# A change to a kernel

A Trainium2 kernel in raw Bass. Each change is traced through the code before it is run; then its result is given, and at the end why.

## The inputs

From the reference program:

~~~python
D_MODEL = 1024
BATCH = 1
SEQ = 1024
DEPTH = 2
CHUNK = 64
Q_BLOCK = 128
CONV_K = 4
EPS = 1e-6
GLA_HEADS = 4
GLA_DK = 64
GLA_DV = 128
GLA_QK = GLA_HEADS * GLA_DK
GLA_WIDTH = GLA_HEADS * GLA_DV
GLA_GATE_RANK = 16
GLA_GATE_TEMP = 16.0
DIFF_HEADS = 4
DIFF_DH = 64
DIFF_DV = 2 * DIFF_DH
DIFF_QK = DIFF_HEADS * 2 * DIFF_DH
DIFF_WIDTH = DIFF_HEADS * DIFF_DV
MIX_WIDTH = GLA_WIDTH + DIFF_WIDTH
GLA_CONV_WIDTH = 2 * GLA_QK + GLA_WIDTH
SPLIT_SIZES = (GLA_QK, GLA_QK, GLA_WIDTH, GLA_GATE_RANK, GLA_WIDTH,
               DIFF_QK, DIFF_QK, DIFF_WIDTH, DIFF_WIDTH)
IN_WIDTH = 2 * GLA_QK + 2 * GLA_WIDTH + GLA_GATE_RANK + 2 * DIFF_QK + 2 * DIFF_WIDTH
DEPTH_2 = 1
MLA_HEADS = 8
MLA_Q_LORA = 256
MLA_KV_LORA = 128
MLA_NOPE_DIM = 64
MLA_ROPE_DIM = 32
MLA_V_DIM = 64
ROPE_THETA = 10000.0
SC_DIM = 256
SC_WIDTH = 3
SSD_HEADS = 4
SSD_HEAD_DIM = 64
SSD_GROUPS = 2
SSD_STATE = 128
SSD_CONV_WIDTH = 4
SSD_CHUNK = 128
FFN_DIM = 2816
FFN_CONV_WIDTH = 3
NORM_EPS = 1e-6
def setup_inputs(seed=0):
    out = dict(first_inputs(seed))
    for name, value in second_inputs(seed + 1).items():
        if name != "x":
            out[name + "_2"] = value
    return out
def setup_inputs(seed=0):
    import zlib
    import numpy as np
    out = dict(_drawn_inputs(seed))
    spreads = {}
    factors = {'norm_g': 5.982,
     'b_gk': 8.0,
     'gla_norm_g': 8.0,
     'qn_g': 8.0,
     'kn_g': 8.0,
     'lam_q1': 5.635,
     'lam_k1': 4.347,
     'lam_q2': 4.485,
     'lam_k2': 5.793,
     'diff_norm_g': 8.0,
     'norm_mix_post_2': 28.408,
     'norm_ffn_pre_2': 20.184,
     'norm_ffn_post_2': 40.248,
     'mla_q_norm_2': 8.0,
     'mla_kv_norm_2': 8.0,
     'ssd_conv_b_2': 25.193,
     'ssd_d_2': 62.608,
     'ssd_norm_2': 37.64,
     'ffn_conv_b_2': 19.897,
     'ssd_dt_bias_2': 8.0,
     'ssd_a_log_2': 5.022}
    for name, (base, spread) in spreads.items():
        noise = np.random.default_rng([zlib.crc32(name.encode()), seed]).standard_normal(out[name].shape)
        drawn = base * np.exp(spread * noise) if base else spread * noise
        out[name] = __import__('jax').numpy.asarray(drawn.astype(out[name].dtype))
    for name, factor in factors.items():
        out[name] = (out[name] * factor).astype(out[name].dtype)
    return out
~~~

## The kernel

This version passes the check below. Parts that the changes do not touch are left out, as marked.

~~~python
import math
from contextlib import ExitStack
import concourse.bass as bass
from concourse import mybir
F32 = mybir.dt.float32
F32R = mybir.dt.float32r
BF16 = mybir.dt.bfloat16
I32 = mybir.dt.int32
ACT = mybir.ActivationFunctionType
ALU = mybir.AluOpType
AX_X = mybir.AxisListType.X
P = 128
S = 1024
D = 1024
NT = S // P
# ... lines 16 to 19 left out
BIG = 1e30
# ... lines 21 to 24 left out
GLA_H, GLA_DK, GLA_DV, RANK = 4, 64, 128, 16
GLA_QK, GLA_W = GLA_H * GLA_DK, GLA_H * GLA_DV
DIFF_H, DIFF_DH, DIFF_DV = 4, 64, 128
DIFF_W = DIFF_H * DIFF_DV
# ... lines 29 to 32 left out
MLA_H, NOPE, ROPE, VD = 8, 64, 32, 64
# ... lines 34 to 36 left out
SSD_H, SSD_P, SSD_N, SSD_DIM = 4, 64, 128, 256
# ... lines 38 to 47 left out
class Count:
    def __init__(self, eng, sem):
        self.eng, self.sem, self.n = eng, sem, 0
    def mark(self, ins):
        ins.then_inc(self.sem, 1)
        self.n += 1
        return self.n
    def settle(self):
        self.eng.wait_ge(self.sem, self.n)
class Machine:
    pass
def semaphores(nc, ctx, m, stage, names):
    out = [ctx.enter_context(nc.semaphore(f"{stage}_{n}")) for n in names.split()]
    m.used.extend(out)
    return out
def build_constants(nc, m):
    with ExitStack() as ctx:
        (filled,) = semaphores(nc, ctx, m, "const", "filled")
        block = ctx.enter_context(nc.Block())
        @block.gpsimd
        def _(pool):
            step = Count(pool, filled)
            for t, v in ((m.ident, 0.0), (m.identb, 0.0), (m.ones, 1.0), (m.tri_up, 1.0), (m.tri_low, 1.0),
                         (m.mask_causal, 0.0), (m.mask_decay, 0.0), (m.eps, EPS)):
                step.mark(pool.memset(t[:, :], v))
            step.settle()
            for t in (m.ident, m.identb):
                step.mark(pool.affine_select(out=t[:, :], in_=t[:, :], compare_op=ALU.not_equal, fill=1.0, base=0,
                                             pattern=[[-1, P]], channel_multiplier=1))
            step.mark(pool.affine_select(out=m.tri_up[:, :], in_=m.tri_up[:, :], compare_op=ALU.is_ge, fill=0.0,
                                         base=0, pattern=[[1, P]], channel_multiplier=-1))
            step.mark(pool.affine_select(out=m.tri_low[:, :], in_=m.tri_low[:, :], compare_op=ALU.is_gt, fill=0.0,
                                         base=0, pattern=[[-1, P]], channel_multiplier=1))
            step.mark(pool.affine_select(out=m.mask_causal[:, :], in_=m.mask_causal[:, :], compare_op=ALU.is_ge,
                                         fill=-BIG, base=0, pattern=[[-1, P]], channel_multiplier=1))
            step.mark(pool.affine_select(out=m.mask_decay[:, :], in_=m.mask_decay[:, :], compare_op=ALU.is_ge,
                                         fill=-BIG, base=0, pattern=[[1, P]], channel_multiplier=-1))
def build_chunk_constants(nc, m):
    with ExitStack() as ctx:
        (filled,) = semaphores(nc, ctx, m, "cconst", "filled")
        block = ctx.enter_context(nc.Block())
# ... lines 89 to 101 stand in the diff
            step.mark(pool.memset(m.suffix16[64:128, 0:64], 0.0))
class Columns:
    def __init__(self, nc, ctx, m, stage, groups, extra, bank):
        self.nc, self.m, self.groups, self.extra, self.bank = nc, m, groups, extra, bank
        self.s_zero, self.s_rows, self.s_turned, self.s_cols, self.s_extra = semaphores(
            nc, ctx, m, stage, "zero rows turned cols extra")
        self.buf = ctx.enter_context(nc.sbuf_tensor(f"{stage}_rows", [P, len(groups), P], F32))
    def zero(self, pool):
        pool.memset(self.buf[:, :, :], 0.0).then_inc(self.s_zero, 1)
    def load(self, queue):
        for dst, src in self.extra:
            queue.dma_start(dst, src, allow_slow_non_contiguous=True).then_inc(self.s_extra, 16)
        queue.wait_ge(self.s_zero, 1)
        for k, (rows, _) in enumerate(self.groups):
            for r, c, w, o, src in rows:
                queue.dma_start(self.buf[r:r + c, k, o:o + w], src).then_inc(self.s_rows, 16)
    def turn(self, pe):
        pe.wait_ge(self.s_rows, 16 * sum(len(rows) for rows, _ in self.groups))
        for k in range(len(self.groups)):
            mm = self.nc.tensor.transpose(self.m.ps[:, self.bank, P * k:P * k + P], self.buf[:, k, :],
                                          self.m.ident[:, :])
        mm.then_inc(self.s_turned, 1)
    def empty(self, dve):
        dve.wait_ge(self.s_turned, 1)
        for k, (_, cols) in enumerate(self.groups):
            self.nc.vector.tensor_copy(cols, self.m.ps[:, self.bank, P * k:P * k + cols.shape[1]]).then_inc(
                self.s_cols, 1)
# ... lines 129 to 132 left out
class FirstWeights:
    N = 2
    def __init__(self, nc, ctx, m, stage, jobs, pieces=1):
        self.nc, self.m = nc, m
        self.s_raw, self.s_hi, self.s_lo = semaphores(nc, ctx, m, stage, "wraw whi wlo")
        self.raw = ctx.enter_context(nc.sbuf_tensor(f"{stage}_wraw", [P, KC * WCOLS // pieces], F32))
        self.parts = []
        for t, job in enumerate(jobs[:self.N]):
            n = job.chunks // pieces
            for k in range(pieces):
                part = Job(job.tag, [src[:, n * k:n * k + n, :] for src in job.srcs], n, job.cols, job.kind)
                self.parts.append((t, part, n * k * job.cols))
    def load(self, sp, only=None):
        for n, (_, part, _) in enumerate(self.parts):
# ... lines 147 to 150 left out
    def high(self, act, n):
        t, part, e = self.parts[n]
        w = part.chunks * part.cols
        act.wait_ge(self.s_raw, sum(16 * len(p.srcs) for _, p, _ in self.parts[:n + 1]))
        self.nc.scalar.activation(self.m.w_hi[:, t, e:e + w], self.raw[:, 0:w], ACT.Copy).then_inc(self.s_hi, 1)
    def low(self, eng, only=None):
        for n, (t, part, e) in enumerate(self.parts):
# ... lines 158 to 163 left out
class LayerStart:
    def __init__(self, nc, ctx, m, rows, lam_rows, lam_src, w_ada):
        self.nc, self.m, self.w_ada, self.lam = nc, m, w_ada, lam_rows
        (self.s_mod, self.s_acc, self.s_prod, self.s_sum, self.s_col, self.s_exp, self.s_own, self.s_gain,
         *self.s_raw) = semaphores(nc, ctx, m, "ada", "mod acc prod sum col exp own gain raw0 raw1 raw2 raw3")
        self.cols = Columns(nc, ctx, m, "lcols", [(rows, m.cols[:, 0:m.N_COLS])],
                            [(lam_rows[:, k, :], src) for k, src in enumerate(lam_src)], bank=7)
        def sb(name, shape):
            return ctx.enter_context(nc.sbuf_tensor("ada_" + name, shape, F32))
# ... lines 173 to 208 left out
    def scalars(self, dve):
        nc, m = self.nc, self.m
        self.own = Count(dve, self.s_own)
# ... lines 212 to 217 left out
        for k in range(2):
            nc.vector.tensor_reduce(self.dot[:, k:k + 1], self.lprod[:, k, :], AX_X, ALU.add).then_inc(self.s_sum, 1)
# ... lines 220 to 223 left out
        nc, m, own, t = self.nc, self.m, self.own, self.t
# ... lines 225 to 238 left out
    def diagonal(self, dve, b):
# ... lines 240 to 243 left out
        nc.vector.tensor_tensor(self.prod[:, :, :], m.ps[:, b, :].rearrange("p (c t) -> p c t", c=4),
                                m.ident[:, :].unsqueeze(1).to_broadcast([P, 4, P]), ALU.mult).then_inc(self.s_prod, 1)
        dve.wait_ge(self.s_prod, b + 1)
        nc.vector.tensor_reduce(self.mod[:, 4 * b:4 * b + 4], self.prod[:, :, :], AX_X, ALU.add).then_inc(
            self.s_col, 1)
    def gains(self, dve):
        nc, m, own = self.nc, self.m, self.own
# ... lines 251 to 258 left out
def stage_norm(nc, m, stage, x, gain, shift, next_jobs, xres=None, layer=None):
    with ExitStack() as ctx:
        s_act, s_r, s_xn, s_xna, s_turned, s_f, s_hi, s_lov, s_lop, s_keep = semaphores(
# ... lines 262 to 264 left out
        ssq = ctx.enter_context(nc.sbuf_tensor(f"{stage}_ssq", [P, NT], F32))
# ... lines 266 to 272 left out
        def part(t, u):
# ... lines 274 to 299 left out
        def _(act):
# ... lines 301 to 315 left out
            if start:
                own.settle()
                act.wait_ge(s_r, 2)
                for i in range(NT // 2, NT):
                    nc.scalar.activation(xn[:, i, :], x[:, i, :], ACT.Copy, scale=r[:, i:i + 1]).then_inc(s_xna, 1)
# ... lines 321 to 336 left out
        def _(dve):
# ... lines 338 to 356 left out
            for u in range(units):
                dve.wait_ge(s_f, u + 1)
                nc.vector.tensor_copy(part(m.hT_hi, u), f[:, u % 4, :]).then_inc(s_hi, 1)
# ... lines 360 to 410 left out
        q.free, q.mm = s_free, s_mm
# ... lines 412 to 581 left out
def stage_gla(nc, m, feat, glrT, z, mix, w_gk, b_gk, next_jobs):
    pairs = GLA_H // 2
    with ExitStack() as ctx:
# ... lines 585 to 587 left out
        def sb(name, shape):
            return ctx.enter_context(nc.sbuf_tensor("gla_" + name, shape, F32))
# ... lines 590 to 596 left out
        sq, ssq, r = sb("sq", [P, GLA_H, GLA_DV]), sb("ssq", [P, 2, GLA_H]), sb("r", [P, 2, GLA_H])
        y = sb("y", [P, 2, GLA_W])
        first = FirstWeights(nc, ctx, m, "gla", next_jobs)
        ps = m.ps
# ... lines 601 to 613 left out
        def _(pe):
# ... lines 615 to 642 left out
            def states(i):
# ... lines 644 to 647 left out
                for c in range(2):
                    rows = slice(64 * c, 64 * c + 64)
# ... lines 650 to 655 left out
            def outputs(i):
# ... lines 657 to 659 left out
                for c in range(2):
                    toks = slice(P * i + 64 * c, P * i + 64 * c + 64)
                    for h in range(GLA_H):
                        rows = slice(64 * (h % 2), 64 * (h % 2) + 64)
# ... lines 664 to 667 left out
            def turn_y(i):
                pe.wait_ge(s_y, i + 1)
                pe.wait_ge(s_dec, 2 * min(i + 3, NT))
                if i >= 1:
                    pe.wait_ge(s_mix, i)
                for h in range(GLA_H):
                    mm = nc.tensor.transpose(ps[:, 3, P * h:P * h + P], y[:, i % 2, P * h:P * h + P], m.ident[:, :])
                mm.then_inc(s_yt, 1)
# ... lines 676 to 689 left out
        def _(act):
            act.preload_act_table_set(LN_EXP)
            own = Count(act, s_act)
            def values(i):
                act.wait_ge(s_turn, i + 1)
                if i >= 2:
                    act.wait_ge(s_u, i - 1)
                nc.scalar.activation(vtok[:, i % 2, :], ps[:, 1, :], ACT.Copy).then_inc(s_kv, 1)
# ... lines 698 to 713 left out
            def norm(i):
                b = i % 2
                act.wait_ge(s_o, i + 1)
# ... lines 717 to 719 left out
                if i >= 2:
                    act.wait_ge(s_y, i - 1)
# ... lines 722 to 726 left out
            def empty_y(i):
                act.wait_ge(s_yt, i + 1)
                nc.scalar.activation(mix[:, 0:4, P * i:P * i + P], ps[:, 3, :].rearrange("p (h t) -> p h t", h=4),
                                     ACT.Copy, scale=m.cols[:, m.C_GLAG:m.C_GLAG + 1]).then_inc(s_mix, 1)
# ... lines 731 to 744 left out
        def _(dve):
# ... lines 746 to 768 left out
            def states(i):
# ... lines 770 to 772 left out
                for c in range(2):
                    n = 2 * i + c
                    if n >= 4:
                        dve.wait_ge(s_o, (n - 4) // 2 + 1)
# ... lines 777 to 783 left out
            def normed(i):
                b = i % 2
                dve.wait_ge(s_r, i + 1)
                if i >= 2:
                    dve.wait_ge(s_yt, i - 1)
                for h in range(GLA_H):
                    ins = nc.vector.scalar_tensor_tensor(out=y[:, b, P * h:P * h + P], in0=o_of(h),
                                                         scalar=r[:, b, h:h + 1], in1=z[:, i, P * h:P * h + P],
                                                         op0=ALU.mult, op1=ALU.mult)
                ins.then_inc(s_y, 1)
# ... lines 794 to 807 left out
def stage_diff_project(nc, m, jobs, qk, ssq, v, z, w_ada, b_gate):
    n_gate = D // WCOLS
    first_v = 4
    def setup(ctx, q):
        q.graw = ctx.enter_context(nc.sbuf_tensor("difp_graw", [P, KC, WCOLS], F32))
        q.sq = ctx.enter_context(nc.sbuf_tensor("difp_sq", [P, 512], F32))
    def pool_job(pool, q, t, job):
# ... lines 815 to 819 left out
        for n in range(4 * (t - first_v), 4 * (t - first_v) + 4):
# ... lines 821 to 823 left out
            pool.tensor_tensor(q.sq[:, :], piece, piece, ALU.mult).then_inc(q.extra["sq"], 1)
# ... lines 825 to 847 left out
    def dve_after(dve, q):
        for n in range(2 * NT):
            dve.wait_ge(q.extra["sq"], n + 1)
# ... lines 851 to 853 left out
    def act_unit(act, q, g, job, u, psum):
# ... lines 855 to 858 left out
        nc.scalar.activation(dst[:, i, cols], psum, ACT.Copy if job.tag == "v" else ACT.Silu).then_inc(
# ... lines 860 to 869 left out
def stage_qk_norm(nc, m, qk, ssq, next_jobs):
    G = 16
    with ExitStack() as ctx:
        s_r, s_act, s_n, s_t, s_hi, s_f, s_lov, s_lop, s_gsum, s_gate = semaphores(
# ... lines 874 to 878 left out
        def part(t, u):
# ... lines 880 to 897 left out
        def _(act):
# ... lines 899 to 902 left out
            nc.scalar.activation(ssq[:, :, :], ssq[:, :, :], ACT.Exp, scale=-0.5).then_inc(s_r, 1)
# ... lines 904 to 912 left out
        def _(dve):
            dve.wait_ge(s_r, 1)
            def scaled(i):
                row = qk[:, i, :].rearrange("p (g d) -> p g d", d=DIFF_DH)
# ... lines 917 to 922 left out
            for i in range(NT):
                if i + 1 < NT:
                    scaled(i + 1)
                for u in (2 * i, 2 * i + 1):
                    dve.wait_ge(s_f, u + 1)
                    nc.vector.tensor_copy(part(m.hT_hi, u), fu(u)).then_inc(s_hi, 1)
# ... lines 929 to 949 left out
class Steps:
    def __init__(self, H):
        self.all = attention_steps(H)
        self.n = len(self.all)
        self.last = {i: max(n for n, (j, _) in enumerate(self.all) if j == i) for i in range(NT)}
    def tile(self, n):
        return self.all[n][0]
    def heads(self, n):
        return self.all[n][1]
    def width(self, n):
        return P * (self.tile(n) + 1)
    def rows(self, flat, n):
        nh, W = len(self.heads(n)), self.width(n)
        return flat.rearrange("p (k s) -> p k s", k=nh)[:, :, 0:W]
    def bank_cols(self, n):
        W = self.width(n)
        return (W, W) if len(self.heads(n)) == 2 else (min(W, 512), max(W - 512, 0))
    def blocks(self, n):
        return [(k, j, 512 * k + P * j) for k in range(len(self.heads(n))) for j in range(self.tile(n) + 1)]
def stage_diff_attention(nc, m, v, z, mix):
# ... lines 970 to 1073 stand in the diff
                                        negate=True).then_inc(s_neg, 1)
# ... lines 1075 to 1102 stand in the diff
                                        ALU.mult).then_inc(s_y, 1)
            def sums(i):
                dve.wait_ge(s_sq, i + 1)
                if i >= 1:
                    dve.wait_ge(s_rr, i)
                nc.vector.tensor_reduce(ssq[:, :], sq.rearrange("p (h d) -> p h d", h=H), AX_X,
# ... lines 1109 to 1143 stand in the diff
            own = Count(act, s_act)
# ... lines 1145 to 1164 stand in the diff
                    act.wait_ge(s_yn, i)
                own.mark(nc.scalar.activation(r[:, :], ssq[:, :], ACT.Ln, bias=m.eps[:, 0:1], scale=1.0 / DIFF_DV))
                own.settle()
# ... lines 1168 to 1191 stand in the diff
def stage_out_gated(nc, m, jobs, mixes, x, xres):
    halves = [(4 * k, mix, i) for i in range(NT) for k, mix in enumerate(mixes)]
    def setup(ctx, q):
        q.tmp = ctx.enter_context(nc.sbuf_tensor("out_tmp", [P, 2, WCOLS], F32))
    def sp_before(sp, q):
        sp.dma_start(x[:, :, :], xres.rearrange("(i p) n -> p i n", p=P)).then_inc(q.extra["x"], 16)
    def act_before(act, q):
        for c, mix, i in halves:
            toks = slice(P * i, P * i + P)
            nc.scalar.activation(m.hT_hi[:, c:c + 4, toks], mix[:, :, toks], ACT.Copy).then_inc(q.extra["mhi"], 1)
    def split_low(dve, q, i):
        for n in (2 * i, 2 * i + 1):
            c, mix, _ = halves[n]
            toks = slice(P * i, P * i + P)
            dve.wait_ge(q.extra["mhi"], n + 1)
            nc.vector.tensor_tensor(m.hT_lo[:, c:c + 4, toks], mix[:, :, toks],
                                    m.hT_hi[:, c:c + 4, toks].bitcast(F32), ALU.subtract).then_inc(q.extra["mlo"], 1)
# ... lines 1209 to 1226 left out
class RopeTables:
    N = ROPE // 2
    MAGIC = 1.5 * 2.0 ** 23
    TURN = (6.28125, 0.00193500518798828125, 2 * math.pi - 6.28125 - 0.00193500518798828125)
    def __init__(self, nc, ctx, m, pos, cos, sin):
        self.nc, self.pos, self.cos, self.sin = nc, pos, cos, sin
        self.s_freq, self.s_dve, self.s_ang = semaphores(nc, ctx, m, "rope", "freq dve ang")
        def sb(name, shape):
            return ctx.enter_context(nc.sbuf_tensor("rope_" + name, shape, F32))
        N = self.N
# ... lines 1237 to 1243 left out
        own = Count(dve, self.s_dve)
# ... lines 1245 to 1280 left out
def stage_mixer_project(nc, m, jobs, yconv, feat, cq, ckv, z, dt):
# ... lines 1282 to 1288 left out
    def act_unit(act, q, g, job, u, psum):
# ... lines 1290 to 1295 left out
        if job.tag == "scc":
            act.wait_ge(q.mm, g + 1)
            nc.scalar.activation(yconv[:, u[0], 512 * u[1]:512 * u[1] + 512], psum, ACT.Copy).then_inc(
# ... lines 1299 to 1318 left out
        own, b = q.extra["sc"], g % NBANK
# ... lines 1320 to 1348 left out
def stage_ssd(nc, m, yconv, feat, z, dt, rows):
    H, W = SSD_H, SSD_DIM
    with ExitStack() as ctx:
        (s_pre, s_pact, s_adt, s_cum, s_exps, s_turn, s_tok, s_sc, s_bc, s_dk, s_sd, s_xdt, s_yd, s_yo, s_st, s_new,
         s_off, s_y, s_act, s_r, s_yn, s_yt, s_f, s_hi, s_lo, s_dve, s_chi, s_clo) = semaphores(
            nc, ctx, m, "ssd", "pre pact adt cum exps turn tok sc bc dk sd xdt yd yo st new off y act r yn yt f hi lo "
            "dve chi clo")
        def sb(name, shape):
            return ctx.enter_context(nc.sbuf_tensor("ssd_" + name, shape, F32))
# ... lines 1358 to 1365 left out
        junk, ssq, r = sb("junk", [P, W]), sb("ssq", [P, 2]), sb("r", [P, 2])
        f = sb("f", [P, 2, W])
        ps = m.ps
        block = ctx.enter_context(nc.Block())
        cum = [ps[:, 7, 32 * k:32 * k + 32].rearrange("p (i h) -> p i h", h=H) for k in range(3)]
        def heads(ap):
            return ap.rearrange("p (h d) -> p h d", h=H)
# ... lines 1373 to 1388 left out
        def _(pe):
# ... lines 1390 to 1416 left out
            def turn_y(i):
                pe.wait_ge(s_yn, i + 1)
                if i >= 1:
                    pe.wait_ge(s_f, i)
                for c in range(2):
                    mm = nc.tensor.transpose(ps[:, 6, P * c:P * c + P], y[:, i % 3, P * c:P * c + P], m.ident[:, :])
                mm.then_inc(s_yt, 1)
            turn(0)
            for i in range(NT):
# ... lines 1426 to 1443 left out
                if i >= 1:
                    pe.wait_ge(s_y, i)
# ... lines 1446 to 1454 left out
        def _(act):
# ... lines 1456 to 1499 left out
            def empty(i):
                act.wait_ge(s_yt, i + 1)
                if i >= 2:
                    act.wait_ge(s_lo, 2 * (i - 1))
                for c in range(2):
                    ins = nc.scalar.activation(f[:, i % 2, P * c:P * c + P], ps[:, 6, P * c:P * c + P], ACT.Copy,
                                               scale=m.bcols[:, m.B_SSDN + c:m.B_SSDN + c + 1])
                ins.then_inc(s_f, 1)
# ... lines 1508 to 1519 left out
        def _(dve):
# ... lines 1521 to 1549 left out
            def normed(i):
                dve.wait_ge(s_r, i + 1)
                nc.vector.tensor_scalar(y[:, i % 3, :], y[:, i % 3, :], r[:, i % 2:i % 2 + 1], None,
                                        ALU.mult).then_inc(s_yn, 1)
# ... lines 1554 to 1593 left out
def stage_latents(nc, m, cq, ckv, cos, sin, cqT, ckvT, kT):
    N = ROPE // 2
    with ExitStack() as ctx:
        s_act, s_r, s_dve, s_n, s_k, s_t, s_e = semaphores(nc, ctx, m, "lat", "act r dve n k t e")
        def sb(name, shape):
            return ctx.enter_context(nc.sbuf_tensor("lat_" + name, shape, F32))
        ssq, r = sb("ssq", [P, 2, NT]), sb("r", [P, 2, NT])
# ... lines 1601 to 1652 left out
def stage_mla_up(nc, m, cqT, ckvT, cos, sin, qT, kT, v, w_q, w_kv):
    H, N = MLA_H, ROPE // 2
    with ExitStack() as ctx:
        s_w, s_q, s_qe, s_dve, s_rope, s_qt, s_qte, s_kv, s_kve = semaphores(
            nc, ctx, m, "up", "w q qe dve rope qt qte kv kve")
        def sb(name, shape):
            return ctx.enter_context(nc.sbuf_tensor("up_" + name, shape, F32))
# ... lines 1660 to 1662 left out
        ps = m.ps
# ... lines 1664 to 1721 left out
        def _(dve):
# ... lines 1723 to 1737 left out
            def empty(i):
                dve.wait_ge(s_qt, i + 1)
                nc.vector.tensor_scalar(qT[:, :, P * i:P * i + P],
                                        ps[0:QK_DIM, 4:6, :].rearrange("p b (h t) -> p (b h) t", h=4),
                                        QK_DIM ** -0.5, None, ALU.mult).then_inc(s_qte, 1)
# ... lines 1743 to 1747 left out
def stage_mla_attention(nc, m, qT, kT, v, next_jobs):
    H = MLA_H
    st = Steps(H)
    n_steps = st.n
    LAG = 3
    with ExitStack() as ctx:
        (s_s, s_neg, s_p, s_pt, s_pt4, s_pt5, s_o, s_rl, s_y, s_yt, s_f, s_hi, s_lo) = semaphores(
            nc, ctx, m, "mla", "s neg p pt pt4 pt5 o rl y yt f hi lo")
        def sb(name, shape):
            return ctx.enter_context(nc.sbuf_tensor("mla_" + name, shape, F32))
        p, pT = sb("p", [P, 2, S]), sb("pT", [P, 2, S])
        nb, l, rl = (sb(name, [P, 4, 2]) for name in ("nb", "l", "rl"))
        y, f = sb("y", [P, 2, H * VD]), sb("f", [P, 512])
        first = FirstWeights(nc, ctx, m, "mla", next_jobs, pieces=2)
        ps = m.ps
        block = ctx.enter_context(nc.Block())
        def s_of(n):
            return st.rows(ps[:, 2 * (n % 2):2 * (n % 2) + 2, :].rearrange("p b n -> p (b n)"), n)
        def ends(n, lag):
            return [i for i in range(NT) if st.last[i] == n - lag]
# ... lines 1768 to 1774 left out
        def _(pe):
            def scores(n):
                i, W = st.tile(n), st.width(n)
                qs = slice(P * i, P * i + P)
# ... lines 1779 to 1789 left out
            def turned(n):
                pe.wait_ge(s_p, n + 1)
                if n >= 1:
                    pe.wait_ge(s_pt4, n)
                    pe.wait_ge(s_pt5, n)
                for i in ends(n, LAG):
                    pe.wait_ge(s_f, i + 1)
                for _, _, c in st.blocks(n):
                    mm = nc.tensor.transpose(ps[:, 4 + c // 512, c % 512:c % 512 + P], p[:, n % 2, c:c + P],
                                             m.ident[:, :])
                mm.then_inc(s_pt, 1)
            def values(n):
                i = st.tile(n)
                pe.wait_ge(s_pt4, n + 1)
                pe.wait_ge(s_pt5, n + 1)
                if n >= 2:
                    pe.wait_ge(s_y, n - 1)
                for k, j, c in st.blocks(n):
                    h = st.heads(n)[k]
                    mm = nc.tensor.matmul(ps[:, 6 + n % 2, VD * k:VD * k + VD], pT[:, n % 2, c:c + P],
                                          v[:, j, VD * h:VD * h + VD], start=(j == 0), stop=(j == i))
                mm.then_inc(s_o, 1)
            def turn_y(i, n):
                pe.wait_ge(s_y, st.last[i] + 1)
                pe.wait_ge(s_pt5, n)
                if i >= 1:
                    pe.wait_ge(s_f, i)
                for c in range(4):
                    mm = nc.tensor.transpose(ps[:, 5, P * c:P * c + P], y[:, i % 2, P * c:P * c + P], m.ident[:, :])
                mm.then_inc(s_yt, 1)
# ... lines 1820 to 1833 left out
        def _(dve):
            def maxima(n):
                nh = len(st.heads(n))
                dve.wait_ge(s_s, n + 1)
                if n >= 4:
                    dve.wait_ge(s_p, n - 3)
                nc.vector.tensor_reduce(nb[:, n % 4, 0:nh], s_of(n), AX_X, ALU.max, negate=True).then_inc(s_neg, 1)
            def finish(n):
                i, c, nh = st.tile(n), n % 4, len(st.heads(n))
                h0 = st.heads(n)[0]
                dve.wait_ge(s_p, n + 1)
                nc.vector.reciprocal(rl[:, c, 0:nh], l[:, c, 0:nh]).then_inc(s_rl, 1)
                dve.wait_ge(s_o, n + 1)
                dve.wait_ge(s_rl, n + 1)
                if i >= 2:
                    dve.wait_ge(s_yt, i - 1)
                nc.vector.tensor_tensor(y[:, i % 2, VD * h0:VD * (h0 + nh)].rearrange("p (k d) -> p k d", k=nh),
                                        ps[:, 6 + n % 2, 0:VD * nh].rearrange("p (k d) -> p k d", k=nh),
                                        rl[:, c, 0:nh].unsqueeze(2).to_broadcast([P, nh, VD]),
                                        ALU.mult).then_inc(s_y, 1)
            def empty(n):
                w = st.bank_cols(n)[0]
                dve.wait_ge(s_pt, n + 1)
                if n >= 2:
                    dve.wait_ge(s_o, n - 1)
                nc.vector.tensor_copy(pT[:, n % 2, 0:w], ps[:, 4, 0:w]).then_inc(s_pt4, 1)
# ... lines 1860 to 1880 left out
        def _(act):
            act.preload_act_table_set(LN_EXP)
            def exps(n):
                c = n % 4
                act.wait_ge(s_neg, n + 1)
                if n >= 2:
                    act.wait_ge(s_pt, n - 1)
                if n >= 4:
                    act.wait_ge(s_y, n - 3)
                for k in range(len(st.heads(n))):
                    ins = nc.scalar.activation(st.rows(p[:, n % 2, :], n)[:, k, :], s_of(n)[:, k, :], ACT.Exp,
                                               bias=nb[:, c, k:k + 1], accum_out=l[:, c, k:k + 1])
                ins.then_inc(s_p, 1)
            def empty(n):
                w = st.bank_cols(n)[1]
                act.wait_ge(s_pt, n + 1)
                if n >= 2:
                    act.wait_ge(s_o, n - 1)
                nc.scalar.activation(pT[:, n % 2, 512:512 + w], ps[:, 5, 0:w], ACT.Copy).then_inc(s_pt5, 1)
# ... lines 1900 to 1935 left out
def stage_post_norm(nc, m, stage, mixed, x, w, dst, w_src=None, x_src=None, x_from=0):
    with ExitStack() as ctx:
        s_w, s_act, s_r, s_dve, s_newv, s_newp, s_st, *s_x = semaphores(
            nc, ctx, m, stage, "w act r dve newv newp st " + " ".join(f"x{i}" for i in range(NT)))
        def sb(name, shape):
            return ctx.enter_context(nc.sbuf_tensor(stage + "_" + name, shape, F32))
        junk, ssq, r = sb("junk", [P, 2, D]), sb("ssq", [P, NT]), sb("r", [P, NT])
        t = sb("t", [P, 4, D])
        block = ctx.enter_context(nc.Block())
        def add(eng, i):
            eng.wait_ge(s_dve, i + 1)
# ... lines 1947 to 1993 left out
def stage_ffn(nc, m, w_up, w_down, y, fcols, work, late_loads):
# ... lines 1995 to 2021 left out
    def setup(ctx, q):
        def sb(name, shape, dt=F32):
            return ctx.enter_context(nc.sbuf_tensor("ffn_" + name, shape, dt))
# ... lines 2025 to 2032 left out
    def act_unit(act, q, g, job, u, psum):
# ... lines 2034 to 2040 left out
        nc.scalar.activation(q.u[:, up, pad + 512 * half:pad + 512 * half + 512], psum, ACT.Copy).then_inc(
# ... lines 2042 to 2049 left out
    def hidden_hi(act, q, j):
# ... lines 2051 to 2053 left out
        nc.scalar.activation(ring[0][:, j % RING, :], q.f, ACT.Copy).then_inc(q.extra["hhi"], 1)
# ... lines 2055 to 2093 left out
        _, grp, half = job.tag
# ... lines 2095 to 2112 left out
def stage_start(nc, m, x, a):
    with ExitStack() as ctx:
        s_x, s_c, s_t = semaphores(nc, ctx, m, "start", "x c t")
# ... lines 2116 to 2149 left out
        def _(pe):
            pe.wait_ge(s_c, 16)
            nc.tensor.transpose(m.ps[:, 0, 0:KC], crow[:, :], m.ident[0:KC, 0:KC]).then_inc(s_t, 1)
# ... lines 2153 to 2174 left out
        def _(sp):
            for s in sems[1::5]:
                sp.sem_clear(s)
        @block.scalar
        def _(act):
            for s in sems[2::5]:
                act.sem_clear(s)
        @block.vector
        def _(dve):
            for s in sems[3::5]:
                dve.sem_clear(s)
        @block.tensor
        def _(pe):
            for s in sems[4::5]:
                pe.sem_clear(s)
def build_first(nc, m, a):
    with ExitStack() as ctx:
# ... lines 2192 to 2198 stand in the diff
        before = len(m.used)
        with nc.Fori(0, DEPTH) as l:
            rows = []
            def row(start, count, width, off, src):
                rows.append((start, count, width, off, src))
            row(m.C_CONV, 32, P, 0, a["conv_w"][l].rearrange("j (c p) -> (j c) p", p=P))
            row(m.C_NORM, KC, P, 0, a["norm_g"][l].rearrange("(c p) -> c p", p=P))
            row(m.C_BADA, 2 * KC, P, 0, a["b_ada"][l, 0:2 * D].rearrange("(c p) -> c p", p=P))
            row(m.C_GLAG, 1, P, 0, a["gla_norm_g"][l].rearrange("(c p) -> c p", p=P))
            row(m.C_DIFFG, 1, P, 0, a["diff_norm_g"][l].rearrange("(c p) -> c p", p=P))
            for c, name in ((m.C_QN, "qn_g"), (m.C_KN, "kn_g")):
                for o in (0, 64):
                    row(c, 1, 64, o, a[name][l].rearrange("(c p) -> c p", p=64))
            w_in = a["w_in"][l]
            gla, diff, outs = gla_jobs(w_in), diff_jobs(w_in), out_jobs(a["w_out"][l])
            with ExitStack() as c1:
                lam_rows = sb("lam_rows", [P, 4, 64], c=c1)
                lam_src = [a[n][l].rearrange("(c p) -> c p", c=1).to_broadcast([P, 64])
                           for n in ("lam_q1", "lam_k1", "lam_q2", "lam_k2")]
                stage_norm(nc, m, "na", m.big, lambda c: m.gain[:, c:c + 1], lambda c: m.shift[:, c:c + 1], gla,
                           a["xres"], (rows, lam_rows, lam_src, a["w_ada"][l]))
            with ExitStack() as c1:
# ... lines 2221 to 2226 left out
                with ExitStack() as c2:
                    v, z = sb("vd", [P, NT, DIFF_W], c=c2), sb("zd", [P, NT, DIFF_W], c=c2)
                    ssq = sb("qk_ssq", [P, NT, 16], c=c2)
# ... lines 2230 to 2236 left out
def build_second(nc, m, a):
    with ExitStack() as ctx:
        def sb(name, shape, dt=F32, c=ctx, side=None):
            return c.enter_context(nc.sbuf_tensor(name, shape, dt, side=side))
# ... lines 2241 to 2276 left out
        rows = work[:, 0:ready + 1, 0:D]
# ... lines 2278 to 2283 left out
def build(nc, a, out):
    m = Machine()
    m.used = []
    with ExitStack() as ctx:
        def sb(name, shape, dt=F32):
            return ctx.enter_context(nc.sbuf_tensor(name, shape, dt))
        m.big = sb("big", [P, 8, S])
        m.ps = ctx.enter_context(nc.psum_tensor("ps", [P, NBANK, 512], F32))
        m.hT_hi, m.hT_lo = sb("hT_hi", [P, KC, S], F32R), sb("hT_lo", [P, KC, S], F32R)
        m.w_hi, m.w_lo = sb("w_hi", [P, 2, KC * WCOLS], F32R), sb("w_lo", [P, 2, KC * WCOLS], F32R)
        m.ident, m.ones = sb("ident", [P, P]), sb("ones", [P, P])
        m.identb = sb("identb", [P, P], BF16)
# ... lines 2296 to 2299 left out
        m.neglam, m.diffg, m.qkg = sb("neglam", [P, 1]), sb("diffg", [P, 1]), sb("qkg", [P, 2])
# ... lines 2301 to 2326 left out
~~~

## The check

Each version is built for the chip and then run in the instruction-level simulator with its race detector on. The run must end, and the outputs must be finite and agree with the reference within bounds. A version can fail by a data race, a semaphore race, a deadlock, NaN or inf, wrong values, a read of memory that it has not written, or a refusal by the build. The simulator fills memory that was never written with NaN and refuses most reads of bytes that still belong to an earlier tile. The race detector takes semaphore waits and drains, with what follows from them, as order. Queue order serves between TensorE's matmuls and transposes, except in the row-tile case below; on another engine it does not order a compute instruction's write after an earlier compute instruction's read, whatever the distance. It also counts as data races, when nothing orders them, two engines on one PSUM bank and 32-partition quadrant, reads included; two matmuls from different row tiles of one tiling mode into one bank and quadrant; and two Pool instructions in which different Q7 cores both read or both write the same 16 partitions, the cores being counted from each operand's start partition. A wait on an engine's compute instruction covers its earlier compute instructions. Most reads of SBUF or PSUM bytes last written under another tensor's name are refused, padding included.

## Change 1, to the kernel above

~~~diff
--- before.py
+++ after.py
@@ -89,13 +89,15 @@
         @block.gpsimd
         def _(pool):
             step = Count(pool, filled)
-            for t, v in ((m.mask_chunk, 0.0), (m.suffix16, 1.0 / 16), (m.chunk16, 0.0)):
+            for t, v in ((m.mask_q, 0.0), (m.mask_k, 0.0), (m.suffix16, 1.0 / 16), (m.chunk16, 0.0)):
                 step.mark(pool.memset(t[:, :], v))
             step.settle()
             step.mark(pool.affine_select(out=m.suffix16[:, :], in_=m.suffix16[:, :], compare_op=ALU.is_gt, fill=0.0,
                                          base=0, pattern=[[-1, P]], channel_multiplier=1))
             step.settle()
-            step.mark(pool.memset(m.mask_chunk[0:64, 64:128], -BIG))
+            for row in (0, 64):
+                step.mark(pool.memset(m.mask_q[row:row + 1, 0:64], 1.0))
+                step.mark(pool.memset(m.mask_k[row:row + 1, 64:128], -BIG))
             step.mark(pool.memset(m.chunk16[0:64, 0:1], 1.0 / 16))
             step.settle()
             step.mark(pool.memset(m.chunk16[64:128, 1:2], 1.0 / 16))
@@ -970,104 +972,114 @@
     H = DIFF_H
     st = Steps(H)
     n_steps = st.n
-    SUM_LAG, TURN_LAG = 2, 4
+    SUM_LAG, TURN_LAG = 4, 6
+    P0, P1, YB = 3, 2, 3
+    TB, OB = 6, 7
     with ExitStack() as ctx:
-        (s_s, s_neg, s_p, s_comb, s_pt, s_pt4, s_pt5, s_o, s_y, s_sq, s_ss, s_rr, s_yz, s_yn, s_yt, s_mix,
-         s_dve, s_act) = semaphores(
-            nc, ctx, m, "att", "s neg p comb pt pt4 pt5 o y sq ss rr yz yn yt mix dve act")
+        (s_s, s_neg, s_p, s_rl, s_cc, s_comb, s_pta, s_ptb, s_ea, s_eb, s_o, s_y, s_sq, s_ss, s_rr, s_yz, s_yn, s_yt,
+         s_mix, s_act) = semaphores(
+            nc, ctx, m, "att", "s neg p rl cc comb pta ptb ea eb o y sq ss rr yz yn yt mix act")
         def sb(name, shape):
             return ctx.enter_context(nc.sbuf_tensor("att_" + name, shape, F32))
-        p = m.big[:, 0:4, :].rearrange("p (e k) s -> p e k s", e=2)
-        pT = m.big[:, 4:6, :]
-        y = m.big[:, 6, :].rearrange("p (e n) -> p e n", e=2)
+        p0, p1 = m.big[:, 0:P0, :], m.big[:, P0:P0 + P1, :]
+        pT = m.big[:, 5:7, :]
         sq = m.big[:, 7, 0:DIFF_W]
+        yown = sb("y", [P, YB - 1, DIFF_W])
+        y = [yown[:, 0, :], yown[:, 1, :], m.big[:, 7, DIFF_W:2 * DIFF_W]]
         nb, l, rl = (sb(name, [P, 4, 2, 2]) for name in ("nb", "l", "rl"))
         cc, ssq, r = sb("cc", [P, 4, 2]), sb("ssq", [P, H]), sb("r", [P, H])
         ps = m.ps
         block = ctx.enter_context(nc.Block())
         def s_of(n, mp):
-            return st.rows(ps[:, 2 * mp:2 * mp + 2, :].rearrange("p b n -> p (b n)"), n)
+            slot = (2 * n + mp) % 3
+            return st.rows(ps[:, 2 * slot:2 * slot + 2, :].rearrange("p b n -> p (b n)"), n)
         def p_of(n, mp):
-            return st.rows(p[:, n % 2, mp, :], n)
+            return st.rows(p1[:, n % P1, :] if mp else p0[:, n % P0, :], n)
         def o_of(n):
-            return ps[:, 6 + n % 2, 0:P * len(st.heads(n))]
+            return ps[:, OB, 0:P * len(st.heads(n))]
         def y_of(n):
             h0 = st.heads(n)[0]
-            return y[:, st.tile(n) % 2, P * h0:P * h0 + P * len(st.heads(n))]
+            return y[st.tile(n) % YB][:, P * h0:P * h0 + P * len(st.heads(n))]
         def ends(n, lag):
             return [i for i in range(NT) if st.last[i] == n - lag]
+        def blocks(n, part):
+            return [b for b in st.blocks(n) if b[2] // 512 == part]
         @block.tensor
         def _(pe):
-            def scores(n, mp):
+            def scores(n):
                 i, W = st.tile(n), st.width(n)
-                rows, qs = slice(64 * mp, 64 * mp + 64), slice(P * i, P * i + P)
+                qs = slice(P * i, P * i + P)
                 if n >= 1:
-                    pe.wait_ge(s_p, 2 * (n - 1) + mp + 1)
+                    pe.wait_ge(s_p, 2 * n - 1)
                 for k, h in enumerate(st.heads(n)):
                     for k0 in range(0, W, 512):
                         ks = slice(k0, min(W, k0 + 512))
-                        out = s_of(n, mp)[:, k, ks]
-                        qh, ql = m.hT_hi[rows, h, qs], m.hT_lo[rows, h, qs]
-                        kh, kl = m.hT_hi[rows, 4 + h, ks], m.hT_lo[rows, 4 + h, ks]
-                        nc.tensor.matmul(out, qh, kh, start=True, stop=False)
+                        for a in range(3):
+                            for mp in range(2):
+                                rows = slice(64 * mp, 64 * mp + 64)
+                                q = (m.hT_lo if a == 2 else m.hT_hi)[rows, h, qs]
+                                key = (m.hT_lo if a == 1 else m.hT_hi)[rows, 4 + h, ks]
+                                mm = nc.tensor.matmul(s_of(n, mp)[:, k, ks], q, key, start=(a == 0),
+                                                      stop=(a == 2 and ks.stop < W))
                         if ks.stop == W:
-                            nc.tensor.matmul(s_of(n, mp)[:, k, W - P:W], m.identb[:, :], m.mask_chunk[:, :],
-                                             start=False, stop=False)
-                        nc.tensor.matmul(out, qh, kl, start=False, stop=False)
-                        mm = nc.tensor.matmul(out, ql, kh, start=False, stop=True)
+                            for mp in range(2):
+                                rows = slice(64 * mp, 64 * mp + 64)
+                                mm = nc.tensor.matmul(s_of(n, mp)[:, k, W - P:W], m.mask_q[rows, :],
+                                                      m.mask_k[rows, :], start=False, stop=True)
                 mm.then_inc(s_s, 1)
-            def turned(n):
-                pe.wait_ge(s_comb, n + 1)
-                if n >= 1:
-                    pe.wait_ge(s_pt4, n)
-                    pe.wait_ge(s_pt5, n)
-                for i in ends(n, TURN_LAG):
-                    pe.wait_ge(s_mix, i + 1)
-                flat = p[:, n % 2, 0, :]
-                for _, _, c in st.blocks(n):
-                    mm = nc.tensor.transpose(ps[:, 4 + c // 512, c % 512:c % 512 + P], flat[:, c:c + P],
-                                             m.ident[:, :])
-                mm.then_inc(s_pt, 1)
-            def values(n):
+            def turned(n, part):
+                if part == 0:
+                    pe.wait_ge(s_comb, n + 1)
+                    if n >= 1:
+                        pe.wait_ge(s_eb, n)
+                    for i in ends(n + 1, TURN_LAG + 1):
+                        pe.wait_ge(s_mix, i + 1)
+                else:
+                    pe.wait_ge(s_ea, n + 1)
+                for _, _, c in blocks(n, part):
+                    mm = nc.tensor.transpose(ps[:, TB, c % 512:c % 512 + P], p0[:, n % P0, c:c + P], m.ident[:, :])
+                mm.then_inc(s_ptb if part else s_pta, 1)
+            def values(n, part):
                 i = st.tile(n)
-                pe.wait_ge(s_pt4, n + 1)
-                pe.wait_ge(s_pt5, n + 1)
-                if n >= 2:
-                    pe.wait_ge(s_y, n - 1)
-                for k, j, c in st.blocks(n):
+                if part == 0:
+                    pe.wait_ge(s_ea, n + 1)
+                    if n >= 1:
+                        pe.wait_ge(s_y, n)
+                else:
+                    pe.wait_ge(s_eb, n + 1)
+                for k, j, c in blocks(n, part):
                     h = st.heads(n)[k]
                     mm = nc.tensor.matmul(o_of(n)[:, P * k:P * k + P], pT[:, n % 2, c:c + P],
                                           v[:, j, P * h:P * h + P], start=(j == 0), stop=(j == i))
-                mm.then_inc(s_o, 1)
+                if part:
+                    mm.then_inc(s_o, 1)
             def turn_y(i, n):
                 pe.wait_ge(s_yn, i + 1)
-                pe.wait_ge(s_pt5, n)
+                pe.wait_ge(s_eb, n)
                 if i >= 1:
                     pe.wait_ge(s_mix, i)
                 for h in range(H):
-                    mm = nc.tensor.transpose(ps[:, 5, P * h:P * h + P], y[:, i % 2, P * h:P * h + P], m.ident[:, :])
+                    mm = nc.tensor.transpose(ps[:, TB, P * h:P * h + P], y[i % YB][:, P * h:P * h + P], m.ident[:, :])
                 mm.then_inc(s_yt, 1)
-            for mp in range(2):
-                scores(0, mp)
-            for n in range(n_steps):
+            scores(0)
+            for n in range(n_steps + 2):
                 if n + 1 < n_steps:
-                    for mp in range(2):
-                        scores(n + 1, mp)
-                if n >= 1:
-                    values(n - 1)
+                    scores(n + 1)
+                for part in range(2):
+                    if 0 <= n - 1 < n_steps:
+                        turned(n - 1, part)
+                    if 0 <= n - 2:
+                        values(n - 2, part)
                 for i in ends(n, TURN_LAG):
-                    turn_y(i, n)
-                turned(n)
-            values(n_steps - 1)
+                    turn_y(i, min(n, n_steps))
             for i in range(NT):
-                if st.last[i] + TURN_LAG >= n_steps:
+                if st.last[i] + TURN_LAG >= n_steps + 2:
                     turn_y(i, n_steps)
         @block.vector
         def _(dve):
-            own = Count(dve, s_dve)
             def maxima(n, mp):
                 nh = len(st.heads(n))
-                dve.wait_ge(s_s, 2 * n + mp + 1)
+                dve.wait_ge(s_s, n + 1)
                 if n >= 4 and mp == 0:
                     dve.wait_ge(s_p, 2 * (n - 4) + 2)
                 nc.vector.tensor_reduce(nb[:, n % 4, mp, 0:nh], s_of(n, mp), AX_X, ALU.max,
@@ -1075,28 +1087,21 @@
             def combine(n):
                 b, nh = n % 4, len(st.heads(n))
                 dve.wait_ge(s_p, 2 * n + 2)
-                own.mark(nc.vector.reciprocal(rl[:, b, :, 0:nh], l[:, b, :, 0:nh]))
-                own.settle()
-                own.mark(nc.vector.scalar_tensor_tensor(out=cc[:, b, 0:nh], in0=l[:, b, 0, 0:nh],
-                                                        scalar=m.neglam[:, 0:1], in1=rl[:, b, 1, 0:nh],
-                                                        op0=ALU.mult, op1=ALU.mult))
-                own.settle()
+                nc.vector.reciprocal(rl[:, b, :, 0:nh], l[:, b, :, 0:nh]).then_inc(s_rl, 1)
+                dve.wait_ge(s_rl, n + 1)
+                nc.vector.scalar_tensor_tensor(out=cc[:, b, 0:nh], in0=l[:, b, 0, 0:nh], scalar=m.neglam[:, 0:1],
+                                               in1=rl[:, b, 1, 0:nh], op0=ALU.mult, op1=ALU.mult).then_inc(s_cc, 1)
+                dve.wait_ge(s_cc, n + 1)
                 for k in range(nh):
                     ins = nc.vector.scalar_tensor_tensor(out=p_of(n, 0)[:, k, :], in0=p_of(n, 1)[:, k, :],
                                                          scalar=cc[:, b, k:k + 1], in1=p_of(n, 0)[:, k, :],
                                                          op0=ALU.mult, op1=ALU.add)
                 ins.then_inc(s_comb, 1)
-            def empty(n):
-                w = st.bank_cols(n)[0]
-                dve.wait_ge(s_pt, n + 1)
-                if n >= 2:
-                    dve.wait_ge(s_o, n - 1)
-                nc.vector.tensor_copy(pT[:, n % 2, 0:w], ps[:, 4, 0:w]).then_inc(s_pt4, 1)
             def finish(n):
                 i, nh = st.tile(n), len(st.heads(n))
                 dve.wait_ge(s_o, n + 1)
-                if i >= 2:
-                    dve.wait_ge(s_yt, i - 1)
+                if i >= YB:
+                    dve.wait_ge(s_yt, i - YB + 1)
                 nc.vector.tensor_tensor(y_of(n).rearrange("p (k d) -> p k d", k=nh),
                                         o_of(n).rearrange("p (k d) -> p k d", k=nh),
                                         rl[:, n % 4, 0, 0:nh].unsqueeze(2).to_broadcast([P, nh, P]),
@@ -1109,35 +1114,44 @@
                                         ALU.add).then_inc(s_ss, 1)
             for mp in range(2):
                 maxima(0, mp)
-            for n in range(n_steps):
+            for n in range(n_steps + 2):
                 if n + 1 < n_steps:
-                    maxima(n + 1, 0)
-                combine(n)
-                if n + 1 < n_steps:
-                    maxima(n + 1, 1)
-                if n >= 1:
-                    finish(n - 1)
+                    for mp in range(2):
+                        maxima(n + 1, mp)
+                if n < n_steps:
+                    combine(n)
+                if n >= 2:
+                    finish(n - 2)
                 for i in ends(n, SUM_LAG):
                     sums(i)
-                empty(n)
-            finish(n_steps - 1)
             for i in range(NT):
-                if st.last[i] + SUM_LAG >= n_steps:
+                if st.last[i] + SUM_LAG >= n_steps + 2:
                     sums(i)
         @block.gpsimd
         def _(pool):
-            for i in range(NT):
-                yi = y[:, i % 2, :]
+            def square(i):
+                yi = y[i % YB]
                 pool.wait_ge(s_y, st.last[i] + 1)
                 if i >= 1:
                     pool.wait_ge(s_ss, i)
                 pool.tensor_tensor(sq, yi, yi, ALU.mult).then_inc(s_sq, 1)
                 pool.wait_ge(s_sq, i + 1)
                 pool.tensor_tensor(yi, yi, z[:, i, :], ALU.mult).then_inc(s_yz, 1)
+            def normed(i):
+                yh = y[i % YB].rearrange("p (h d) -> p h d", h=H)
                 pool.wait_ge(s_yz, i + 1)
                 pool.wait_ge(s_rr, i + 1)
-                yh = yi.rearrange("p (h d) -> p h d", h=H)
                 pool.tensor_tensor(yh, yh, r[:, :].unsqueeze(2).to_broadcast([P, H, P]), ALU.mult).then_inc(s_yn, 1)
+            for n in range(n_steps + 2):
+                for i in ends(n, SUM_LAG - 1):
+                    square(i)
+                for i in ends(n, SUM_LAG + 1):
+                    normed(i)
+            for i in range(NT):
+                if st.last[i] + SUM_LAG - 1 >= n_steps + 2:
+                    square(i)
+                if st.last[i] + SUM_LAG + 1 >= n_steps + 2:
+                    normed(i)
         @block.scalar
         def _(act):
             act.preload_act_table_set(LN_EXP)
@@ -1145,20 +1159,23 @@
             def exps(n, mp):
                 b, nh = n % 4, len(st.heads(n))
                 act.wait_ge(s_neg, 2 * n + mp + 1)
-                if n >= 2 and mp == 0:
-                    act.wait_ge(s_pt, n - 1)
+                if mp == 0 and n >= P0:
+                    act.wait_ge(s_ptb, n - P0 + 1)
+                if mp == 1 and n >= P1:
+                    act.wait_ge(s_comb, n - P1 + 1)
                 if n >= 4 and mp == 0:
                     act.wait_ge(s_y, n - 3)
                 for k in range(nh):
                     ins = nc.scalar.activation(p_of(n, mp)[:, k, :], s_of(n, mp)[:, k, :], ACT.Exp,
                                                bias=nb[:, b, mp, k:k + 1], accum_out=l[:, b, mp, k:k + 1])
                 ins.then_inc(s_p, 1)
-            def empty(n):
-                w = st.bank_cols(n)[1]
-                act.wait_ge(s_pt, n + 1)
+            def empty(n, part):
+                w = st.bank_cols(n)[part]
+                act.wait_ge(s_ptb if part else s_pta, n + 1)
                 if n >= 2:
                     act.wait_ge(s_o, n - 1)
-                nc.scalar.activation(pT[:, n % 2, 512:512 + w], ps[:, 5, 0:w], ACT.Copy).then_inc(s_pt5, 1)
+                nc.scalar.activation(pT[:, n % 2, 512 * part:512 * part + w], ps[:, TB, 0:w],
+                                     ACT.Copy).then_inc(s_eb if part else s_ea, 1)
             def norm(i):
                 act.wait_ge(s_ss, i + 1)
                 if i >= 1:
@@ -1168,24 +1185,24 @@
                 nc.scalar.activation(r[:, :], r[:, :], ACT.Exp, scale=-0.5).then_inc(s_rr, 1)
             def empty_y(i):
                 act.wait_ge(s_yt, i + 1)
-                nc.scalar.activation(mix[:, 0:4, P * i:P * i + P], ps[:, 5, :].rearrange("p (h t) -> p h t", h=4),
+                nc.scalar.activation(mix[:, 0:4, P * i:P * i + P], ps[:, TB, :].rearrange("p (h t) -> p h t", h=4),
                                      ACT.Copy, scale=m.diffg[:, 0:1]).then_inc(s_mix, 1)
             for mp in range(2):
                 exps(0, mp)
-            for n in range(n_steps):
-                if n + 1 < n_steps:
-                    for mp in range(2):
-                        exps(n + 1, mp)
-                for i in ends(n, TURN_LAG):
+            for n in range(n_steps + 2):
+                for i in ends(n, TURN_LAG + 1):
                     empty_y(i)
-                if st.bank_cols(n)[1]:
-                    empty(n)
+                for part in range(2):
+                    if 0 <= n - 1 < n_steps:
+                        empty(n - 1, part)
+                    if n + 1 < n_steps:
+                        exps(n + 1, part)
                 for i in ends(n, SUM_LAG):
                     norm(i)
             for i in range(NT):
-                if st.last[i] + SUM_LAG >= n_steps:
+                if st.last[i] + SUM_LAG >= n_steps + 2:
                     norm(i)
-                if st.last[i] + TURN_LAG >= n_steps:
+                if st.last[i] + TURN_LAG + 1 >= n_steps + 2:
                     empty_y(i)
 def out_jobs(w_out):
     return [Job("out", wtile(w_out, WCOLS * j, WCOLS), KC, WCOLS, "T") for j in range(D // WCOLS)]
@@ -2192,7 +2209,7 @@
         def sb(name, shape, dt=F32, c=ctx, side=None):
             return c.enter_context(nc.sbuf_tensor(name, shape, dt, side=side))
         m.suffix16, m.chunk16 = sb("suffix16", [P, P]), sb("chunk16", [P, 2])
-        m.mask_chunk = sb("mask_chunk", [P, P], BF16)
+        m.mask_q, m.mask_k = sb("mask_q", [P, P], BF16), sb("mask_k", [P, P], BF16)
         m.gate = sb("gate", [P, D])
         build_chunk_constants(nc, m)
         stage_start(nc, m, m.big, a)
~~~

### Trace

1. Hunks in order.
 - Chunk constants: `mask_chunk` gives way to `mask_q`, `mask_k` (bf16, Pool memsets on rows 0 and 64).
 - Head of `stage_diff_attention`: lags 4 and 6, p0 three slots, p1 two, pT in big rows 5-6, three y buffers (two in new `att_y`), 20 semaphores.
 - TensorE: scores use three rotating two-bank slots (banks 0-5), transposes bank 6, outputs bank 7, steps split into parts.
 - VectorE: `empty` gone, `s_rl` and `s_cc` replace `own`, finish lags by 2.
 - Pool: `square` and `normed` split. ScalarE: empties both parts.
 - `build_first`: the two mask allocations.

2. Names and space. The semaphore string has 20 words and the tuple 20 names. `own` has no remaining user in the shown VectorE code. `att_y` adds 2*512*4 = 4096 bytes, and the masks add 256 net. The full total cannot be formed from the printed lines. `stage_diff_project`, inside the same v/z scope, allocates `graw` (KC*WCOLS floats) and `sq` (2048 bytes), so growth of 4 KiB looks modest.

3. Does the new mask compute the old one? Row 0 has `mask_q[0:1, 0:64]` = 1 and `mask_k[0:1, 64:128]` = -BIG; all else in rows 0-63 is zero. The product is -BIG for queries 0-63 and keys 64-127, exactly the removed block. Row 64 repeats it for mp=1. Both are bf16 operands starting at partition 0 or 64, matching score row tiles. 0 times -1e30 is finite.

4. Do the Pool memsets race? The full memsets and the select are settled first. A row-64 memset starts counting cores at 64, so core 0 writes group 64-79. `chunk16[0:64]`, unsettled behind it, uses cores 0-3 on partitions 0-63. Row 0 is core 0 in group 0-15. No group gets two cores. `chunk16[64:128]` follows a settle. Closed.

5. Score slots. `slot = (2 * n + mp) % 3`: n=0 uses 0,1; n=1 uses 2,0; n=2 uses 1,2. Slot of (n,0) was held by (n-2,1), slot of (n,1) by (n-1,0). TensorE waits `s_p >= 2n-1`, meaning exps up to index 2n-2, which is (n-1,0), and so (n-2,1) too. Each exps waited for its maxima through `s_neg`, so both readers are finished. This also orders the cross-row-tile rewrites, which queue order would not. Within a step the two row tiles stay in different slots, and the mask matmul uses its own tile. Every bank gets `start` at a=0 once, and the mask adds last. The single `s_s` increment sits on the last matmul, and by the check's rule a wait covers the earlier ones.

6. Bank 6. `turned(n,0)` waits `s_eb >= n`, `turned(n,1)` waits `s_ea >= n+1`. `turn_y(i, n)` waits `s_eb >= n`; in iteration n the last transpose was step n-1, so that is exact. The next `turned` waits `s_mix` through `ends(n + 1, TURN_LAG + 1)`: for step n-1 this is last = n-7, the tile turned in the preceding iteration. Exact again. ScalarE is now the only reader of bank 6.

7. Bank 7. `values(n,0)` waits `s_y >= n`, so finish(n-1) has read it. With two heads, part 0 completes columns 0-127 before part 1's start clears the bits. With one head, part 0 does j 0-3 and part 1 continues from j=4; only banks 6 and 0-5 are written between, so the written bits survive. Finish waits `s_o`, incremented only at part 1.

8. SBUF reuse. p0 slot n%3: exps(n,0) waits `s_ptb >= n-2`, the transposes of n-3. p1 slot n%2: exps(n,1) waits `s_comb >= n-1`, combine n-2. pT: `s_o >= n-1`, values n-2. nb: `s_p >= 2(n-4)+2`. rl: combine(n) waits both exps, and exps(n,0) waited `s_y >= n-3`, so finish(n-4) had read it. cc: the same path goes through `s_ptb` and back to `s_comb >= n-2`. Reciprocal to cc is ordered by `s_rl`, cc to its scalar use by `s_cc`.

9. The y ring. Finish of tile i≥3 waits `s_yt >= i-2`, so tile i-3 has been transposed. `sq` takes columns 0-511 of row 7, y[2] columns 512-1023: disjoint. `square(i+1)` rewrites sq after `s_ss >= i+1`; `normed(i)` may come after square(i+1) but uses another y buffer, and `norm(i+1)` waits `s_yn` before replacing r. Could yz(i+1) meet normed(i)'s wait early? The wait on `s_sq` within square(i+1) covers the earlier Pool yz(i), so counts rise in order.

10. Do the loops progress? `attention_steps` is left out; from `bank_cols`, two heads fit only up to W=512, giving lasts 1,3,5,7,11,15,19,23 in the natural order and 24 steps. First trips: PE n=0 issues scores(1) after `s_p >= 1`; n=1 issues scores(2), turned(0), no values. ScalarE n=1: empty(0,0), exps(2,0), empty(0,1), exps(2,1); `s_comb >= 1` for the latter comes from VectorE n=0.

11. Middle trip, n=8. Scores(9) needs s_p 17, exps(8,0) of ScalarE trip 7. ScalarE first does empty_y(0), needing turn_y(0) of PE trip 7; that needs normed(0), norm(0) in trip 5, sums(0) in trip 5, square(0) after finish(1). square(1), ahead of normed(0), needs finish(3) and sums(0), both VectorE trip 5. VectorE finish(6), tile 3, needs s_yt 1 and values(6,1); turned(7,1) ahead of it needs empty(7,0), which precedes ScalarE's later exps. No cycle.

12. Last trips. n=24: turned(23), values(22), empty(23). n=25: values(23), finish(23), turn_y(6, 24), with s_eb reaching 24. Afterwards: square(7), sums(7), normed(7), turn_y(7); ScalarE has empty_y(6) since 19+7=26, then norm(7) and empty_y(7). Each tile is handled exactly once in every loop, and s_yn 7 for norm(7) comes from normed(6) at Pool trip 24.

13. Weighing: the riskiest new access is the score write that moves a bank from one row tile to the other, and `pe.wait_ge(s_p, 2 * n - 1)` closes it. The residual doubt is the unseen space total and any unseen user of `mask_chunk`. No fault follows from the printed lines, so the forecast is that the check passes.

Verdict before the run: it passes the check (chance of passing: 90 in 100).

### Result

The version passed the check. It also gave the right result on a Trainium2 chip.

## Why change 1 passed

A near version deadlocked:

~~~text
DeadlockException: Deadlock detected!
simulate(): machine quiescent with 38 timeline(s) still parked — deadlock:
  core 0 I-5319: parked on SemWait { wait: SyncWait { sync_type: semaphore, id: 224, ant_name: Some("att_y"), wait_mode: sem_ge_imm, wait_value: Some(5), wait_reg: None }, receive_overhead_ns: 29 }
  core 0 I-6053: parked on SemWait { wait: SyncWait { sync_type: semaphore, id: 230, ant_name: Some("att_yt"), wait_mode: sem_ge_imm, wait_value: Some(1), wait_reg: None }, receive_overhead_ns: 7 }
[cut]
~~~

From that version to this one (the hunks that bear on the fault; one other is left out):

~~~diff
--- before.py
+++ after.py
@@ -974,5 +974,5 @@
     n_steps = st.n
     SUM_LAG, TURN_LAG = 4, 6
-    P0, P1 = 3, 2
+    P0, P1, YB = 3, 2, 3
     TB, OB = 6, 7
     with ExitStack() as ctx:
@@ -984,6 +984,7 @@
         p0, p1 = m.big[:, 0:P0, :], m.big[:, P0:P0 + P1, :]
         pT = m.big[:, 5:7, :]
-        y = m.big[:, 7, :].rearrange("p (e n) -> p e n", e=2)
-        sq = sb("sq", [P, DIFF_W])
+        sq = m.big[:, 7, 0:DIFF_W]
+        yown = sb("y", [P, YB - 1, DIFF_W])
+        y = [yown[:, 0, :], yown[:, 1, :], m.big[:, 7, DIFF_W:2 * DIFF_W]]
         nb, l, rl = (sb(name, [P, 4, 2, 2]) for name in ("nb", "l", "rl"))
         cc, ssq, r = sb("cc", [P, 4, 2]), sb("ssq", [P, H]), sb("r", [P, H])
@@ -999,5 +1000,5 @@
         def y_of(n):
             h0 = st.heads(n)[0]
-            return y[:, st.tile(n) % 2, P * h0:P * h0 + P * len(st.heads(n))]
+            return y[st.tile(n) % YB][:, P * h0:P * h0 + P * len(st.heads(n))]
         def ends(n, lag):
             return [i for i in range(NT) if st.last[i] == n - lag]
@@ -1059,5 +1060,5 @@
                     pe.wait_ge(s_mix, i)
                 for h in range(H):
-                    mm = nc.tensor.transpose(ps[:, TB, P * h:P * h + P], y[:, i % 2, P * h:P * h + P], m.ident[:, :])
+                    mm = nc.tensor.transpose(ps[:, TB, P * h:P * h + P], y[i % YB][:, P * h:P * h + P], m.ident[:, :])
                 mm.then_inc(s_yt, 1)
             scores(0)
@@ -1100,6 +1101,6 @@
                 i, nh = st.tile(n), len(st.heads(n))
                 dve.wait_ge(s_o, n + 1)
-                if i >= 2:
-                    dve.wait_ge(s_yt, i - 1)
+                if i >= YB:
+                    dve.wait_ge(s_yt, i - YB + 1)
                 nc.vector.tensor_tensor(y_of(n).rearrange("p (k d) -> p k d", k=nh),
                                         o_of(n).rearrange("p (k d) -> p k d", k=nh),
@@ -1130,13 +1131,13 @@
         def _(pool):
             def square(i):
-                yi = y[:, i % 2, :]
+                yi = y[i % YB]
                 pool.wait_ge(s_y, st.last[i] + 1)
                 if i >= 1:
                     pool.wait_ge(s_ss, i)
-                pool.tensor_tensor(sq[:, :], yi, yi, ALU.mult).then_inc(s_sq, 1)
+                pool.tensor_tensor(sq, yi, yi, ALU.mult).then_inc(s_sq, 1)
                 pool.wait_ge(s_sq, i + 1)
                 pool.tensor_tensor(yi, yi, z[:, i, :], ALU.mult).then_inc(s_yz, 1)
             def normed(i):
-                yh = y[:, i % 2, :].rearrange("p (h d) -> p h d", h=H)
+                yh = y[i % YB].rearrange("p (h d) -> p h d", h=H)
                 pool.wait_ge(s_yz, i + 1)
                 pool.wait_ge(s_rr, i + 1)
~~~

The near break is the y ring, at tile 2. TensorE trip 7 runs `values(5, 0)`, whose `pe.wait_ge(s_y, n)` needs 5, before `turn_y(0, 7)`. `s_y` 5 comes from `finish(4)`, the first step of tile 2.

With two buffers, `if i >= 2: dve.wait_ge(s_yt, i - 1)` made `finish(4)` wait for `s_yt` 1, which only `turn_y(0, 7)` gives. It stands behind the wait for 5 in the same queue, a cycle. The message shows exactly `att_y` at 5 and `att_yt` at 1. It does not name the instructions, so matching I-5319 and I-6053 to them is likely, though both values fit.

Here `YB` is 3, and `if i >= YB: dve.wait_ge(s_yt, i - YB + 1)` gives tile 2 no wait. Tile 3 first waits in `finish(6)`, for `s_yt` 1. `values(7, 0)`, which needs `s_y` 7, stands in trip 9, after `turn_y(0, 7)`. Tile 4 needs `s_yt` 2 in `finish(8)`; `turn_y(1, 9)` in trip 9 precedes `values(9, 0)` in trip 11. Later tiles have four steps, hence more distance. The deciding rule is the code's: a wait must not need an increment queued behind it.

The trace in hindsight. The forecast was right. Steps 9 and 11 come nearest: they give tile 3's wait and `turn_y(0)` in trip 7, but never set `values(5, 0)` and its `s_y` 5 against `turn_y(0)`, so the tightest point went untested.
Step 7, "only banks 6 and 0-5 are written between": between the two parts only bank 6 is written.
Step 11, "ScalarE first does empty_y(0)": that runs in trip 8, after `exps(8,0)` in trip 7.
Step 13 calls the score slots the "riskiest new access"; the y ring is the place the near run shows breaking.
Step 2's "looks modest" was a guess on an unformed total, and step 10 inferred the left-out `attention_steps`. The pass settles the space and `mask_chunk` doubts.

To carry over. When a consumer is moved to a later trip in a software pipeline, find the first wait for a reused buffer and check that the release it needs is not queued behind a wait on that same consumer's output.
